# Two-layer model: gated attention, token mixing, convolution and feed-forward blocks

A Trainium2 kernel in raw Bass, and a series of changes to it. Each change is traced through the code, then its result is given.

The sync engine streams every weight slab in two halves into the four slots of `raw`; the scalar engine rounds each half into `w_hi`, and the vector engine subtracts to get the remainder in `w_lo`. The tensor engine multiplies a chunk into one of four PSUM banks `acc`, the scalar engine copies a low part out, and the vector engine adds the two into `sums` and hands that to the consumer: scaling (ahead of softmax or convolution) or the update of `x`. Operands of `mix_out` and `conv_out` lie in `mix`, one rounded half and one remainder half for each of 16 tiles. Order between engines, and within the vector engine, comes from counting semaphores, and `turn.at` gives the count for a static pass or for a pass of a `Fori` loop.

## The inputs

The reference program's inputs, by name, type and shape:

~~~text
x: float32 [1, 256, 2048]
ev_norm: float32 [1, 2048]
ev_w_in: float32 [1, 2048, 4632]
ev_q_gain: float32 [1, 128]
ev_k_gain: float32 [1, 3, 128]
ev_cmp_pe: float32 [1, 32, 128]
ev_cmp_k_w1: float32 [1, 32, 128, 128]
ev_cmp_k_w2: float32 [1, 128, 128]
ev_cmp_v_w1: float32 [1, 32, 128, 128]
ev_cmp_v_w2: float32 [1, 128, 128]
ev_gmlp_norm: float32 [1, 8, 128]
ev_gmlp_ws: float32 [1, 8, 128, 128]
ev_gmlp_b: float32 [1, 8, 128]
ev_w_out: float32 [1, 2048, 2048]
od_norm: float32 [1, 2048]
od_w_in: float32 [1, 2048, 6144]
od_conv_w: float32 [1, 3, 2048]
od_w_out: float32 [1, 2048, 2048]
ffn_norm: float32 [2, 2048]
ffn_w_in: float32 [2, 2048, 11264]
ffn_conv_w: float32 [2, 3, 5632]
ffn_conv_b: float32 [2, 5632]
ffn_w_down: float32 [2, 5632, 2048]
~~~

## The kernel

This version passes the check below. Parts that the changes do not touch are left out, as marked.

~~~python
from contextlib import ExitStack
import concourse.bass as bass
from concourse import mybir
F32 = mybir.dt.float32
F32R = mybir.dt.float32r
ACT = mybir.ActivationFunctionType
ALU = mybir.AluOpType
AX_X = mybir.AxisListType.X
P = 128
TOK = 256
D_MODEL = 2048
KT = D_MODEL // P
D_FF = 5632
FT = D_FF // P
HALF_FT = FT // 2
FF_SLAB_TILES = HALF_FT // 2
HEADS, KV, GROUP = 8, 2, 4
CMP_BLOCK, CMP_STRIDE = 32, 16
N_CMP = (TOK - CMP_BLOCK) // CMP_STRIDE + 1
CMP_PAD = 16
EPS = 1e-6
NEG = -1e30
SMALL = 1e-30
WIDE = KT * P
NARROW = FF_SLAB_TILES * P
AHEAD = 3
RING = 4
BANKS = 4
# ... lines 29 to 51 left out
STAGES = plan()
TOTAL = sum(st.slabs for st in STAGES.values())
# ... lines 54 to 59 left out
    def __init__(self, i=None, k=0):
        self.i, self.k = i, k
    def at(self, base, step):
        return base + step * self.k if self.i is None else self.i * step + base
def wait(eng, sem, value):
    if not isinstance(value, int) or value > 0:
        eng.wait_ge(sem, value)
def build(nc, io):
    with ExitStack() as ctx:
        def sb(name, shape, dt=F32):
            return ctx.enter_context(nc.sbuf_tensor(name, shape, dt))
        def sem(name):
            return ctx.enter_context(nc.semaphore(name))
# ... lines 73 to 95 left out
        with nc.sbuf_tensor("hidden", [P, HALF_FT, 2 * TOK], F32R) as hidden:
            pass
        mix = sb("mix", [P, KT, 2 * TOK], F32R)
        with nc.sbuf_tensor("kvc", [P, 4, TOK], F32) as kvc:
# ... lines 100 to 103 left out
        with nc.sbuf_tensor("blk", [P, CMP_BLOCK, KV * N_CMP], F32) as blk:
# ... lines 105 to 121 left out
        with nc.sbuf_tensor("w2", [P, 2, P], F32) as w2:
            w2k, w2v = w2[:, 0, :], w2[:, 1, :]
        vn = sb("vn", [P, 2, P])
        with nc.sbuf_tensor("hv", [P, KV, P], F32) as hv:
# ... lines 126 to 136 left out
        acc = [ctx.enter_context(nc.psum_tensor(f"acc{b}", [P, 512], F32)) for b in range(BANKS)]
        bank4, bank5, bank6, bank7 = (ctx.enter_context(nc.psum_tensor(f"bank{b}", [P, 512], F32)) for b in range(4, 8))
# ... lines 139 to 151 left out
        block = ctx.enter_context(nc.Block())
        def ring(slab):
            return slab % RING
        def blk_hl(which):
            n = CMP_BLOCK * 2 * KV * N_CMP
            flat = mix[:, :, :].rearrange("p k t -> p (k t)")
            return flat[:, which * n:(which + 1) * n].rearrange("p (l c) -> p l c", l=CMP_BLOCK)
        def ahead_width(stage, turn, slab):
            return stage.width if turn.i is not None else width_of(slab)
        def turns(eng, stage, per_turn, body):
# ... lines 162 to 168 left out
        def kn_chunk(t):
            i = K_CHUNKS.index(t)
            return kn[:, i // 2, i % 2, :]
        @block.sync
        def _(sp):
            def load_slab(stage, turn, j, src, step, src0):
                slab = turn.at(stage.slab0 + j, step)
                for half in range(2):
                    static = 2 * (stage.slab0 + j) + half
                    slot = static % RING
                    w = stage.width // 2
                    piece = turn.at(static - RING + 1, 2 * step)
                    wait(sp, s["lo_made"], piece)
                    sp.dma_start(raw[:, slot, 0:w], src(turn.at(src0 + j, step), half * w, w)).then_inc(raw_in[slot], 16)
                return slab
            def load_stage(stage, src, src0=0):
                first = stage.slabs % 2 + (0 if stage.slab0 else RING // 2)
                for j in range(first):
                    load_slab(stage, Turn(), j, src, 2, src0)
                with sp.Fori(0, (stage.slabs - first) // 2) as i:
                    for j in range(2):
                        load_slab(stage, Turn(i), first + j, src, 2, src0)
            def stream(name):
                t = io[name]
                def src(n, lo, w):
                    if isinstance(n, int):
                        return t[n, :, lo:lo + w]
                    return t[bass.ds(n, 1), :, lo:lo + w].rearrange("a p w -> (a p) w")
# ... lines 197 to 213 left out
            for quarter in range(4):
                k = KT // 4
                sp.wait_ge(s["x_updated"], done + (quarter + 1) * k)
                sp.dma_start(io["out"][quarter * k:(quarter + 1) * k].rearrange("k p t -> p k t"),
                             x[:, quarter * k:(quarter + 1) * k, :]).then_inc(s["out_stored"], 16)
            sp.wait_ge(s["out_stored"], 64)
        @block.gpsimd
        def _(pool):
            n_par = 0
            for dst, name in ((gains[:, :, :], "gains"), (ffn_cw[:, :, :, :], "ffn_cw"), (od_cw[:, :, :], "od_cw"),
                              (w2k, "w2k"), (w2v, "w2v"), (pe_t[:, :], "pe"), (q_gain[:, 0:1], "q_gain"),
                              (k_gain[:, :], "k_gain"), (g_gain[:, :], "g_gain")):
                pool.dma_start(dst, io[name]).then_inc(s["params_in"], 16)
                n_par += 1
            assert n_par == N_PARAMS
            pool.memset(ones[:, :], 1.0).then_inc(s["consts_made"], 1)
            pool.memset(ident[:, :], 1.0).then_inc(s["consts_made"], 1)
            pool.memset(causal[:, :], 0.0).then_inc(s["consts_made"], 1)
            pool.memset(cmp_neg[:, :, :], 0.0).then_inc(s["consts_made"], 1)
            pool.memset(cmp_keep[:, :, :], 1.0).then_inc(s["consts_made"], 1)
            pool.wait_ge(s["consts_made"], 5)
            pool.affine_select(out=ident[:, :], in_=ident[:, :], pattern=[[-1, P]], compare_op=ALU.is_equal,
                               fill=0.0, base=0, channel_multiplier=1).then_inc(s["consts_made"], 1)
            pool.affine_select(out=causal[:, P:TOK], in_=causal[:, P:TOK], pattern=[[-1, P]], compare_op=ALU.is_ge,
                               fill=NEG, base=0, channel_multiplier=1).then_inc(s["consts_made"], 1)
            for half in range(2):
                for dst, fill in ((cmp_neg, NEG), (cmp_keep, 0.0)):
                    pool.affine_select(out=dst[:, half, :], in_=dst[:, half, :], pattern=[[-CMP_STRIDE, CMP_PAD]],
                                       compare_op=ALU.is_ge, fill=fill, base=half * P - (CMP_BLOCK - 1),
                                       channel_multiplier=1).then_inc(s["consts_made"], 1)
            for g in range(HEADS):
                b = g % 2
                wait(pool, s["g_biased"], g - 1)
                pool.dma_start(ws[:, b, :], io["ws"][g]).then_inc(s["ws_in"], 16)
                pool.wait_ge(s["ws_in"], 16 * (g + 1))
                pool.dma_start(g_bias[:, b, :], io["g_bias"][g:g + 1, :].broadcast_to([P, P])).then_inc(s["bias_in"], 16)
                pool.wait_ge(s["bias_in"], 16 * (g + 1))
                pool.affine_select(out=ws[:, b, :], in_=ws[:, b, :], pattern=[[1, P]], compare_op=ALU.is_ge,
                                   fill=0.0, base=0, channel_multiplier=-1).then_inc(s["ws_masked"], 1)
        @block.tensor
        def _(pe):
# ... lines 255 to 262 left out
            def chunk(stage, turn, step, j, rhs, tiles, ready=None):
                c = stage.chunk0 + j
                bank = acc[c % BANKS]
                wait(pe, s["chunk_summed"], turn.at(c - BANKS + 1, step))
                n = stage.per_chunk
                for part in range(n):
                    slab = stage.slab0 + n * j + part
                    pe.wait_ge(s["lo_made"], turn.at(2 * (slab + 1), 2 * n * step))
                    for t in range(tiles):
                        k = part * tiles + t
                        if ready:
                            ready(k)
                        mm = tile_products(bank, ring(slab), t, rhs(k), TOK, k == 0, k == n * tiles - 1)
                    mm.then_inc(s["slab_used"], 1)
            def when_x_split(norm):
                def ready(k):
                    if k == 0:
                        pe.wait_ge(s["x_split"], norm * KT + KT - 4)
                    if k >= KT - 4:
                        pe.wait_ge(s["x_split"], norm * KT + k + 1)
# ... lines 283 to 288 left out
            def x_tile(k):
                return xn[:, k, :]
            def mix_tile(k):
                return mix[:, k, :]
# ... lines 293 to 317 left out
            for which in range(2):
# ... lines 319 to 322 left out
                for part in range(2):
                    slab = cp.slab0 + 2 * which + part
                    pe.wait_ge(s["lo_made"], 2 * (slab + 1))
                    for t in range(KT):
                        pos = part * KT + t
# ... lines 328 to 340 left out
                for g in range(KV):
                    mm = pe.matmul(bank7[:, g * P:(g + 1) * P], hv[:, g, :], w2v, start=True, stop=True)
                mm.then_inc(s["vc_made"], 1)
            pe.wait_ge(s["aux_read"], 9)
            hd = STAGES["heads"]
            def heads_turn(turn):
                def head(j, k=0):
                    return turn.at(j + 1 + k, GROUP)
                def bank_of(t):
                    return acc[(hd.chunk0 + t) % BANKS]
                def mean_square(j):
                    pe.wait_ge(s["q_squared"], head(j))
                    for half in range(2):
                        mm = pe.matmul(bank_of(j)[:, half:half + 1], sq[:, j % 2, half * P:(half + 1) * P], ones[:, 0:1],
                                       start=True, stop=True)
                    mm.then_inc(s["q_ms_made"], 1)
# ... lines 357 to 372 left out
                def turn_probs(j):
                    pe.wait_ge(s["probs_scaled"], head(j))
                    if j:
                        pe.wait_ge(s["head_rounded"], turn.at(2 * j, 2 * GROUP))
                    for b in range(2):
                        pe.transpose(bank7[:, b * TOK:b * TOK + P], p0[:, b, :], ident[:, :])
# ... lines 379 to 411 left out
                for t in range(3 * GROUP):
# ... lines 413 to 417 left out
                    for step, j in todo.get(t, []):
                        step(j)
                pe.wait_ge(s["head_rounded"], turn.at(2 * GROUP, 2 * GROUP))
                pe.wait_ge(s["g_biased"], head(3))
            with pe.Fori(0, KV) as g:
                heads_turn(Turn(g))
            def out_projection(stage, base):
                def ready(k):
                    if k == 0:
                        pe.wait_ge(s["mix_split"], base + KT)
                for j in range(BANKS):
                    chunk(stage, Turn(), BANKS, j, mix_tile, KT, ready if j == 0 else None)
                with pe.Fori(1, KT // BANKS) as i:
                    for j in range(BANKS):
                        chunk(stage, Turn(i), BANKS, j, mix_tile, KT)
            out_projection(STAGES["mix_out"], 0)
            for layer in range(2):
                if layer:
                    st = STAGES["conv_in"]
                    for j in range(12):
                        chunk(st, Turn(), 12, j, x_tile, KT, when_x_split(2) if j == 0 else None)
                        if j == 0:
                            sum_of_squares(2)
                    with pe.Fori(1, st.chunks // 12) as i:
                        for j in range(12):
                            chunk(st, Turn(i), 12, j, x_tile, KT)
                    out_projection(STAGES["conv_out"], KT)
                for half in range(2):
                    st = STAGES["up", layer, half]
                    if half == 0:
                        for j in range(BANKS):
                            chunk(st, Turn(), BANKS, j, x_tile, KT, when_x_split(1 + 2 * layer) if j == 0 else None)
                            if j == 0:
# ... lines 451 to 456 left out
                    def ready(k):
                        if k == 0:
                            pe.wait_ge(s["h_split"], base + HALF_FT - 4)
                        if k >= HALF_FT - 4:
                            pe.wait_ge(s["h_split"], base + k + 1)
                    for j in range(BANKS):
                        chunk(st, Turn(), BANKS, j, lambda k: hidden[:, k, :], FF_SLAB_TILES, ready if j == 0 else None)
# ... lines 464 to 467 left out
        def _(act):
            def round_slab(stage, turn, j, step):
# ... lines 470 to 474 left out
                round_at(turn, static, step, w)
            def round_at(turn, static, step, w):
                h = w // 2
                wait(act, s["slab_used"], turn.at(static - RING + 1, step))
                for half in range(2):
                    piece = 2 * static + half
                    slot = piece % RING
                    act.wait_ge(raw_in[slot], turn.at(16 * (piece // RING + 1), 16 * step // 2))
                    act.activation(w_hi[:, ring(static), half * h:(half + 1) * h], raw[:, slot, 0:h], ACT.Copy).then_inc(s["hi_made"], 1)
            def copy_lo(stage, turn, j, step, per_turn=None):
                c = stage.chunk0 + j
# ... lines 486 to 497 left out
            def root_mean(norm):
                act.wait_ge(s["norm_summed"], norm + 1)
                act.activation(rms[:, :], bank4[:, 0:TOK], ACT.Sqrt, bias=eps[:, :], scale=1.0 / D_MODEL).then_inc(s["rms_made"], 1)
# ... lines 501 to 524 left out
            for t in range(kv.slabs):
# ... lines 526 to 531 left out
                if t in K_CHUNKS:
                    act.wait_ge(s["kv_scaled"], t + 1)
                    wait(act, s["aux_made"], t - 4 if K_CHUNKS.index(t) >= 2 else 0)
                    act.activation(sq[:, K_CHUNKS.index(t) % 2, :], kn_chunk(t), ACT.Square).then_inc(s["k_squared"], 1)
                if t == GATE_CHUNK:
# ... lines 537 to 539 left out
            for t in range(cp.slabs):
# ... lines 541 to 543 left out
                if t % 2:
                    which = t // 2
                    act.wait_ge(s["slab_used"], cp.slab0 + t + 1)
                    n = KV * N_CMP
                    wait(act, s["cmp_sum"], which)
                    act.activation(prod[:, 0:n], (bank4, bank5)[which][:, n:2 * n], ACT.Copy).then_inc(s["cmp_lo"], 1)
                    act.wait_ge(s["cmp_sum"], which + 1)
                    dst = (hk, hv)[which][:, :, 0:N_CMP]
                    act.activation(dst, sums[:, 0:n].rearrange("p (g n) -> p g n", g=KV), ACT.Gelu_apprx_tanh).then_inc(s["cmp_gelu"], 1)
            act.wait_ge(s["kc_copied"], 1)
            act.activation(kct[:, 1, :], kct[:, 0, :], ACT.Square).then_inc(s["kc_squared"], 1)
            act.wait_ge(s["kc_ms"], 1)
            act.activation(kct[:, 2, :], bank6[:, 0:KV * CMP_PAD], ACT.Sqrt, bias=eps[:, :], scale=1.0 / P).then_inc(s["kc_rms"], 1)
            act.wait_ge(s["vc_made"], 1)
            act.activation(vtok[:, :, 0, :], bank7[:, 0:KV * P].rearrange("p (g f) -> p g f", g=KV), ACT.Copy).then_inc(s["vc_copied"], 1)
            hd = STAGES["heads"]
            def heads_turn(turn):
                def head(j, k=0):
                    return turn.at(j + 1 + k, GROUP)
                def bank_of(t):
                    return acc[(hd.chunk0 + t) % BANKS]
                def q_root(j):
                    act.wait_ge(s["q_ms_made"], head(j))
                    act.activation(q_rms[:, j, :], bank_of(j)[:, 0:2], ACT.Sqrt, bias=eps[:, :], scale=1.0 / P).then_inc(s["q_rms_made"], 1)
                def exponentials(j):
                    act.wait_ge(s["max_scaled"], head(j))
                    for half in range(2):
                        act.activation(pc[:, half, :], pc[:, half, :], ACT.Exp, bias=stat[:, 1, half, 0:1],
                                       scale=q_r[:, j, half:half + 1])
                        for b in range(2):
                            src = (p0, p1)[half][:, b, :]
                            e = act.activation(src, src, ACT.Exp, bias=stat[:, 1, half, 1 + b:2 + b],
                                               scale=q_r[:, j, half:half + 1], accum_out=stat[:, 2, half, 1 + b:2 + b])
                    e.then_inc(s["exp_done"], 1)
                def copy_turned(j):
                    act.wait_ge(s["turned"], head(j))
                    act.activation(pt0[:, :, :].rearrange("p b t -> p (b t)"), bank7[:, :], ACT.Copy).then_inc(s["turned_a"], 1)
                def v_root(j):
                    act.wait_ge(s["v_centred"], head(j))
                    for half in range(2):
                        e = act.activation(v_act[:, half * P:(half + 1) * P], vn[:, half, :], ACT.Square,
                                           accum_out=vstd[:, 2, half:half + 1])
                    e.then_inc(s["v_squared"], 1)
                    act.wait_ge(s["v_squared"], head(j))
                    act.activation(vstd[:, 0, :], vstd[:, 2, :], ACT.Sqrt, bias=eps[:, :], scale=1.0 / P).then_inc(s["v_std"], 1)
                todo = {1: [(q_root, 0)], 2: [(exponentials, 0), (q_root, 1)], 3: [(q_root, 2)],
                        4: [(q_root, 3), (copy_turned, 0), (exponentials, 1)], 5: [(v_root, 0)],
                        6: [(copy_turned, 1), (exponentials, 2)], 7: [(v_root, 1)],
                        8: [(copy_turned, 2), (exponentials, 3)], 9: [(v_root, 2)],
                        10: [(copy_turned, 3)], 11: [(v_root, 3)]}
                for t in range(3 * GROUP):
                    round_slab(hd, turn, t, 3 * GROUP)
                    copy_lo(hd, turn, t, 3 * GROUP)
                    if t < GROUP:
                        act.wait_ge(s["q_scaled"], head(t))
                        if t >= 2:
                            act.wait_ge(s["q_ms_made"], head(t - 2))
                        act.activation(sq[:, t % 2, :], cvc[:, t % 2, :], ACT.Square).then_inc(s["q_squared"], 1)
                    elif t % 2 == 0:
                        j = (t - GROUP) // 2
                        act.wait_ge(s["v_scaled"], head(j))
                        act.activation(v_act[:, :], scaled[:, :], ACT.Gelu_apprx_tanh).then_inc(s["v_gelu"], 1)
                    else:
                        j = (t - GROUP) // 2
                        act.wait_ge(s["u_scaled"], head(j))
                        act.activation(u_act[:, :], prod[:, :], ACT.Gelu_apprx_tanh).then_inc(s["u_gelu"], 1)
                    for step, j in todo.get(t, []):
                        step(j)
            with act.Fori(0, KV) as g:
                heads_turn(Turn(g))
            def out_projection(stage, norm, updated):
                def body(turn):
                    for j in range(BANKS):
                        for p in range(stage.per_chunk):
                            round_slab(stage, turn, stage.per_chunk * j + p, stage.per_chunk * BANKS)
                        copy_lo(stage, turn, j, BANKS)
                        if norm is not None:
                            square_x(norm * KT, turn, j, BANKS, updated)
                turns(act, stage, BANKS * stage.per_chunk, body)
            out_projection(STAGES["mix_out"], 1, 0)
            for layer in range(2):
# ... lines 625 to 627 left out
                    def body(turn):
                        for j in range(12):
                            round_slab(st, turn, j, 12)
                            copy_lo(st, turn, j, 12)
# ... lines 632 to 634 left out
                for half in range(2):
# ... lines 636 to 638 left out
                    def body(turn):
                        for j in range(4):
                            round_slab(st, turn, j, 4)
                            copy_lo(st, turn, j, 4)
                            if j % 2:
                                act.wait_ge(s["conv_c"], turn.at(pair0 + KT * layer + j // 2 + 1, 2))
                                f = turn.at(tile0 + j // 2, 2)
                                bias = ffn_cw[:, layer, f, 3:4] if isinstance(f, int) else \
                                    ffn_cw[:, layer, bass.ds(f, 1), 3:4].rearrange("p a b -> p (a b)")
                                act.activation(sil[:, j // 2, :], cvc[:, j // 2, :], ACT.Silu, bias=bias).then_inc(s["silu_done"], 1)
                    turns(act, st, 4, body)
                    out_projection(STAGES["down", layer, half], 2 if half == 1 and layer == 0 else None,
                                   (1 if layer == 0 else 4) * KT + half * KT)
        @block.vector
        def _(dve):
# ... lines 654 to 658 left out
            def subtract_at(turn, static, step, w):
                h = w // 2
                for half in range(2):
                    piece = 2 * static + half
                    dve.wait_ge(s["hi_made"], turn.at(piece + 1, 2 * step))
                    part = slice(half * h, (half + 1) * h)
                    dve.tensor_tensor(w_lo[:, ring(static), part], raw[:, piece % RING, 0:h],
                                      w_hi[:, ring(static), part].bitcast(F32), ALU.subtract).then_inc(s["lo_made"], 1)
                if half:
                    dve.wait_ge(s["lo_made"], turn.at(2 * static + 1, 2 * step))
            def sum_chunk(stage, turn, j, step):
                c = stage.chunk0 + j
                dve.wait_ge(s["lo_copied"], turn.at(c + 1, step))
                dve.tensor_tensor(sums[:, :], acc[c % BANKS][:, 0:TOK], lo_part[:, c % 2, :], ALU.add).then_inc(s["chunk_summed"], 1)
                dve.wait_ge(s["chunk_summed"], turn.at(c + 1, step))
                return sums[:, :]
            def tile_of(t, tile):
                return t[:, tile, :] if isinstance(tile, int) else t[:, bass.ds(tile, 1), :].rearrange("p a t -> p (a t)")
            def split_x(norm, turn, j, step):
# ... lines 678 to 680 left out
                hl = tile_of(xn, tile)
                dve.tensor_scalar(hl[:, 0:TOK], tile_of(x, tile), gain, None, ALU.mult).then_inc(s["x_rounded"], 1)
                dve.wait_ge(s["x_rounded"], turn.at(first + 1, step))
                dve.scalar_tensor_tensor(hl[:, TOK:2 * TOK], tile_of(x, tile), gain, hl[:, 0:TOK].bitcast(F32),
                                         ALU.mult, ALU.subtract).then_inc(s["x_split"], 1)
                dve.wait_ge(s["x_squared"], turn.at(first + 1, step))
                wait(dve, s["ssq_added"], turn.at(first, step))
                dve.tensor_tensor(ssq[:, :], ssq[:, :], sq[:, j % 2, :], ALU.add).then_inc(s["ssq_added"], 1)
            def inverse_rms(norm):
                dve.wait_ge(s["rms_made"], norm + 1)
                dve.reciprocal(rstd[:, :], rms[:, :]).then_inc(s["rstd_made"], 1)
                dve.memset(ssq[:, :], 0.0).then_inc(s["ssq_cleared"], 1)
                dve.wait_ge(s["rstd_made"], norm + 1)
                dve.wait_ge(s["ssq_cleared"], norm + 1)
            def conv3(src, weight, dst, count, step_value):
                dve.tensor_scalar(cva[:, :], src[:, 2:TOK + 2], weight(2), None, ALU.mult).then_inc(s["conv_a"], 1)
                dve.wait_ge(s["conv_a"], step_value)
                dve.scalar_tensor_tensor(cvb[:, :], src[:, 1:TOK + 1], weight(1), cva[:, :], ALU.mult, ALU.add).then_inc(s["conv_b"], 1)
                dve.wait_ge(s["conv_b"], step_value)
                dve.scalar_tensor_tensor(dst, src[:, 0:TOK], weight(0), cvb[:, :], ALU.mult, ALU.add).then_inc(s["conv_c"], 1)
            dve.memset(gp[:, :, 0:2], 0.0).then_inc(s["pads_made"], 1)
            dve.memset(ssq[:, :], 0.0).then_inc(s["pads_made"], 1)
            dve.memset(hk[:, :, :], 0.0).then_inc(s["pads_made"], 1)
            dve.memset(hv[:, :, :], 0.0).then_inc(s["pads_made"], 1)
            dve.memset(pcp[:, :, :], 0.0).then_inc(s["pads_made"], 1)
            dve.memset(stat[:, 3, :, :], EPS).then_inc(s["pads_made"], 1)
            dve.wait_ge(s["pads_made"], N_PADS)
            for a in range(AHEAD):
# ... lines 709 to 711 left out
            dve.wait_ge(s["consts_made"], N_CONSTS)
            dve.tensor_scalar(q_gain[:, 1:2], q_gain[:, 0:1], float(P) ** -0.5, None, ALU.mult).then_inc(s["qg_made"], 1)
            for n in range(KT):
                split_x(0, Turn(), n, 1)
            kv = STAGES["kv"]
            def after_aux(t):
                if t in K_CHUNKS:
# ... lines 719 to 723 left out
                    dve.scalar_tensor_tensor(kn_chunk(t), kn_chunk(t), k_gain[:, 1 + b:2 + b], sil[:, 1, :],
                                             ALU.mult, ALU.mult).then_inc(s["k_normed"], 1)
            def make_blocks(which):
                src = kvc[:, 2 * which:2 * which + 2, :].rearrange("p g (m b) -> p b g m", b=CMP_STRIDE)
# ... lines 728 to 738 left out
            for t in range(kv.slabs):
# ... lines 740 to 751 left out
                if t in V_CHUNKS and V_CHUNKS.index(t) >= 2:
                    dve.wait_ge(s["aux_made"], V_CHUNKS[V_CHUNKS.index(t) - 2] - 3)
                dve.tensor_tensor(dst, total, rstd[:, :], ALU.mult).then_inc(s["kv_scaled"], 1)
                if t in (1, 3):
                    dve.wait_ge(s["kv_scaled"], t + 1)
# ... lines 757 to 772 left out
            dve.wait_ge(s["kc_recip"], 1)
            dve.scalar_tensor_tensor(kcn[:, :], kct[:, 0, :], k_gain[:, 0:1], kcn[:, :], ALU.mult, ALU.mult).then_inc(s["kc_normed"], 1)
            dve.wait_ge(s["vc_copied"], 1)
            dve.wait_ge(s["aux_read"], 9)
            hd = STAGES["heads"]
            def split_mix(src, tile, count):
                hl = tile_of(mix, tile)
                dve.tensor_copy(hl[:, 0:TOK], src).then_inc(s["mix_rounded"], 1)
                dve.wait_ge(s["mix_rounded"], count)
                return dve.tensor_tensor(hl[:, TOK:2 * TOK], src, hl[:, 0:TOK].bitcast(F32), ALU.subtract)
            def heads_turn(turn):
                def head(j, k=0):
                    return turn.at(j + 1 + k, GROUP)
                def bank_of(t):
                    return acc[(hd.chunk0 + t) % BANKS]
                def q_inverse(j):
                    dve.wait_ge(s["q_rms_made"], head(j))
                    dve.reciprocal(q_r[:, j, :], q_rms[:, j, :]).then_inc(s["q_recip"], 1)
                def softmax(j):
                    dve.wait_ge(s["scores_made"], head(j))
                    dve.wait_ge(s["q_recip"], head(j))
                    dve.tensor_tensor(p0[:, :, :], bank5[:, 0:2 * P].rearrange("p (b t) -> p b t", b=2),
                                      causal[:, P:TOK].unsqueeze(1).broadcast_to([P, 2, P]), ALU.add).then_inc(s["masked"], 1)
                    dve.tensor_tensor(p1[:, :, :], bank6[:, :].rearrange("p (b t) -> p b t", b=2),
                                      causal[:, :].unsqueeze(1).broadcast_to([P, 2, TOK]), ALU.add).then_inc(s["masked"], 1)
                    dve.tensor_tensor(pc[:, :, :], bank5[:, 2 * P:2 * P + 2 * CMP_PAD].rearrange("p (b t) -> p b t", b=2),
                                      cmp_neg[:, :, :], ALU.add).then_inc(s["masked"], 1)
                    dve.wait_ge(s["masked"], turn.at(3 * (j + 1), 3 * GROUP))
                    dve.tensor_reduce(stat[:, 0, 0, 1:3], p0[:, :, :], AX_X, ALU.max, negate=True).then_inc(s["maxed"], 1)
                    dve.tensor_reduce(stat[:, 0, 1, 1:3], p1[:, :, :], AX_X, ALU.max, negate=True).then_inc(s["maxed"], 1)
                    dve.tensor_reduce(stat[:, 0, :, 0:1].rearrange("p a b -> p (a b)"), pc[:, :, :], AX_X, ALU.max, negate=True).then_inc(s["maxed"], 1)
                    dve.wait_ge(s["maxed"], turn.at(3 * (j + 1), 3 * GROUP))
                    dve.scalar_tensor_tensor(stat[:, 1, :, :], stat[:, 0, :, :], -NEG / 10, q_r[:, j, :].unsqueeze(2).broadcast_to([P, 2, 3]),
                                             ALU.min, ALU.mult).then_inc(s["max_scaled"], 1)
                    dve.wait_ge(s["exp_done"], head(j))
                    dve.tensor_tensor(pc[:, :, :], pc[:, :, :], cmp_keep[:, :, :], ALU.mult).then_inc(s["cmp_masked"], 1)
                    dve.wait_ge(s["cmp_masked"], head(j))
                    dve.tensor_reduce(stat[:, 2, :, 0:1].rearrange("p a b -> p (a b)"), pc[:, :, :], AX_X, ALU.add).then_inc(s["cmp_summed"], 1)
                    dve.wait_ge(s["cmp_summed"], head(j))
                    dve.tensor_scalar(stat[:, 0, :, :], stat[:, 2, :, :], SMALL, None, ALU.max).then_inc(s["sum_floored"], 1)
                    dve.wait_ge(s["sum_floored"], head(j))
                    dve.reciprocal(stat[:, 1, :, :], stat[:, 0, :, :]).then_inc(s["sum_recip"], 1)
                    dve.wait_ge(s["sum_recip"], head(j))
                    gate = gates[:, :, bass.ds(turn.at(j, GROUP), 1), :].rearrange("p a h b -> p a (h b)")
                    dve.tensor_tensor(stat[:, 0, :, :], stat[:, 1, :, :], gate, ALU.mult).then_inc(s["weight_made"], 1)
                    dve.wait_ge(s["weight_made"], head(j))
                    for half in range(2):
# ... lines 820 to 824 left out
                def copy_turned(j):
                    dve.wait_ge(s["turned"], head(j))
                    dve.tensor_copy(pt1[:, :, :].rearrange("p b t -> p (b t)"), bank4[:, :]).then_inc(s["turned_b"], 1)
                def take_head(j):
                    dve.wait_ge(s["head_made"], head(j))
                    hl = tile_of(mix, turn.at(j, GROUP))
                    dve.tensor_copy(hl[:, 0:TOK], bank7[:, 0:TOK]).then_inc(s["head_rounded"], 1)
                    dve.wait_ge(s["head_rounded"], turn.at(2 * j + 1, 2 * GROUP))
                    dve.tensor_tensor(hl[:, TOK:2 * TOK], bank7[:, 0:TOK], hl[:, 0:TOK].bitcast(F32), ALU.subtract).then_inc(s["head_rounded"], 1)
                def norm_values(j):
                    dve.wait_ge(s["v_turned"], head(j))
# ... lines 836 to 838 left out
                    dve.wait_ge(s["v_summed"], head(j))
                    dve.tensor_scalar(mv[:, 1, :], mv[:, 0, :], 1.0 / P, None, ALU.mult).then_inc(s["v_mean"], 1)
                    dve.wait_ge(s["v_mean"], head(j))
                    for half in range(2):
                        e = dve.tensor_scalar(vn[:, half, :], bank[:, half * P:(half + 1) * P], mv[:, 1, half:half + 1],
                                              None, ALU.subtract)
                    e.then_inc(s["v_centred"], 1)
                    dve.wait_ge(s["v_std"], head(j))
                    dve.reciprocal(vstd[:, 1, :], vstd[:, 0, :]).then_inc(s["v_recip"], 1)
                    dve.wait_ge(s["v_recip"], head(j))
                    for half in range(2):
                        e = dve.tensor_scalar(vn[:, half, :], vn[:, half, :], vstd[:, 1, half:half + 1], None, ALU.mult)
                    e.then_inc(s["v_normed"], 1)
                def take_group(j):
                    dve.wait_ge(s["g_mixed"], head(j))
                    if j == 0:
                        dve.wait_ge(s["bias_in"], turn.at(16, 16 * GROUP))
                    else:
                        dve.wait_ge(s["bias_in"], turn.at(16 * (j + 1), 16 * GROUP))
                    bank = bank_of(GROUP + 2 * j)
                    gain = g_gain[:, bass.ds(turn.at(j, GROUP), 1)]
                    dve.scalar_tensor_tensor(cva[:, :].rearrange("p (a t) -> p a t", a=2), bank[:, 0:TOK].rearrange("p (a t) -> p a t", a=2),
                                             gain, g_bias[:, j % 2, :].unsqueeze(1).broadcast_to([P, 2, P]),
                                             ALU.mult, ALU.add).then_inc(s["g_biased"], 1)
                    dve.wait_ge(s["g_biased"], head(j))
                    dve.wait_ge(s["u_gelu"], head(j))
                    dve.tensor_tensor(cvb[:, :], cva[:, :], u_act[:, :], ALU.mult).then_inc(s["g_prod"], 1)
                    dve.wait_ge(s["g_prod"], head(j))
                    split_mix(cvb[:, :], turn.at(HEADS + j, GROUP), head(j)).then_inc(s["mix_split"], 1)
                todo = {1: [(q_inverse, 0)], 2: [(softmax, 0), (q_inverse, 1)], 3: [(q_inverse, 2)],
                        4: [(q_inverse, 3), (copy_turned, 0), (softmax, 1)], 5: [(take_head, 0), (norm_values, 0)],
# ... lines 870 to 873 left out
                for t in range(3 * GROUP):
                    subtract_slab(hd, turn, t, 3 * GROUP)
                    total = sum_chunk(hd, turn, t, 3 * GROUP)
                    if t < GROUP:
                        dve.tensor_tensor(cvc[:, t % 2, :], total, rstd[:, :], ALU.mult).then_inc(s["q_scaled"], 1)
                        dve.wait_ge(s["q_scaled"], head(t))
                        dve.tensor_scalar(qn[:, t, :], cvc[:, t % 2, :], q_gain[:, 1:2], None, ALU.mult).then_inc(s["q_gained"], 1)
                    elif t % 2 == 0:
                        dve.tensor_tensor(scaled[:, :], total, rstd[:, :], ALU.mult).then_inc(s["v_scaled"], 1)
                    else:
                        dve.tensor_tensor(prod[:, :], total, rstd[:, :], ALU.mult).then_inc(s["u_scaled"], 1)
                    for step, j in todo.get(t, []):
                        step(j)
            with dve.Fori(0, KV) as g:
                heads_turn(Turn(g))
            dve.wait_ge(s["head_rounded"], 2 * HEADS)
            for _ in range(1):
                dve.tensor_copy(cva[:, 0:1], cvb[:, 0:1]).then_inc(s["mix_split"], KT - HEADS)
            def out_projection(stage, norm, updated):
                def body(turn):
                    for j in range(BANKS):
                        for p in range(stage.per_chunk):
                            subtract_slab(stage, turn, stage.per_chunk * j + p, stage.per_chunk * BANKS)
                        total = sum_chunk(stage, turn, j, BANKS)
                        tile = turn.at(j, BANKS)
                        dve.tensor_tensor(tile_of(x, tile), tile_of(x, tile), total, ALU.add).then_inc(s["x_updated"], 1)
                        dve.wait_ge(s["x_updated"], turn.at(updated + j + 1, BANKS))
                        if norm is not None:
                            split_x(norm, turn, j, BANKS)
                turns(dve, stage, BANKS * stage.per_chunk, body)
            out_projection(STAGES["mix_out"], 1, 0)
            for layer in range(2):
                if layer:
                    inverse_rms(2)
                    st = STAGES["conv_in"]
                    def body(turn):
                        for j in range(12):
                            subtract_slab(st, turn, j, 12)
                            total = sum_chunk(st, turn, j, 12)
                            n, kind = j // 3, j % 3
                            done = turn.at(n + 1, 4)
                            tile = turn.at(n, 4)
                            if kind == 0:
                                dve.tensor_tensor(prod[:, :], total, rstd[:, :], ALU.mult).then_inc(s["c_scaled"], 1)
                            elif kind == 1:
                                dve.tensor_tensor(scaled[:, :], total, rstd[:, :], ALU.mult).then_inc(s["b_in_scaled"], 1)
                                dve.wait_ge(s["c_scaled"], done)
                                dve.wait_ge(s["b_in_scaled"], done)
                                dve.tensor_tensor(gp[:, n % 2, 2:TOK + 2], prod[:, :], scaled[:, :], ALU.mult).then_inc(s["cx_made"], 1)
                                dve.wait_ge(s["cx_made"], done)
                                def weight(tap):
                                    if isinstance(tile, int):
                                        return od_cw[:, tile, tap:tap + 1]
                                    return od_cw[:, bass.ds(tile, 1), tap:tap + 1].rearrange("p a b -> p (a b)")
                                conv3(gp[:, n % 2, :], weight, cvc[:, n % 2, :], None, turn.at(2 * HALF_FT + n + 1, 4))
                            else:
                                dve.tensor_tensor(scaled[:, :], total, rstd[:, :], ALU.mult).then_inc(s["b_scaled"], 1)
                                dve.wait_ge(s["b_scaled"], done)
                                dve.wait_ge(s["conv_c"], turn.at(2 * HALF_FT + n + 1, 4))
                                dve.tensor_tensor(cva[:, :], cvc[:, n % 2, :], scaled[:, :], ALU.mult).then_inc(s["bc_made"], 1)
                                dve.wait_ge(s["bc_made"], done)
                                split_mix(cva[:, :], tile, turn.at(HEADS + n + 1, 4)).then_inc(s["mix_split"], 1)
                    turns(dve, st, 12, body)
                    out_projection(STAGES["conv_out"], 3, 3 * KT)
                inverse_rms(1 + 2 * layer)
                for half in range(2):
# ... lines 940 to 942 left out
                    def body(turn):
                        for j in range(4):
                            subtract_slab(st, turn, j, 4)
                            total = sum_chunk(st, turn, j, 4)
                            n = j // 2
                            done = turn.at(pair0 + n + 1, 2)
                            f = turn.at(tile0 + n, 2)
                            if j % 2 == 0:
                                dve.tensor_tensor(gp[:, n, 2:TOK + 2], total, rstd[:, :], ALU.mult).then_inc(s["gate_scaled"], 1)
                                dve.wait_ge(s["gate_scaled"], done)
                                def weight(tap):
                                    if isinstance(f, int):
                                        return ffn_cw[:, layer, f, tap:tap + 1]
                                    return ffn_cw[:, layer, bass.ds(f, 1), tap:tap + 1].rearrange("p a b -> p (a b)")
                                conv3(gp[:, n, :], weight, cvc[:, n, :], None, turn.at(pair0 + KT * layer + n + 1, 2))
                            else:
                                dve.tensor_tensor(scaled[:, :], total, rstd[:, :], ALU.mult).then_inc(s["up_scaled"], 1)
                                dve.wait_ge(s["up_scaled"], done)
                                dve.wait_ge(s["silu_done"], done)
                                dve.tensor_tensor(prod[:, :], scaled[:, :], sil[:, n, :], ALU.mult).then_inc(s["h_made"], 1)
                                dve.wait_ge(s["h_made"], done)
                                hl = tile_of(hidden, turn.at(n, 2))
                                dve.tensor_copy(hl[:, 0:TOK], prod[:, :]).then_inc(s["h_rounded"], 1)
                                dve.wait_ge(s["h_rounded"], done)
                                dve.tensor_tensor(hl[:, TOK:2 * TOK], prod[:, :], hl[:, 0:TOK].bitcast(F32),
                                                  ALU.subtract).then_inc(s["h_split"], 1)
                    turns(dve, st, 4, body)
                    out_projection(STAGES["down", layer, half], 2 if half == 1 and layer == 0 else None,
                                   (1 if layer == 0 else 4) * KT + half * KT)
K_CHUNKS = [4, 5, 8, 9]
V_CHUNKS = [6, 7, 10, 11]
GATE_CHUNK = 12
N_PARAMS = 9
N_CONSTS = 11
N_PADS = 6
def kernel(x, ev_norm, ev_w_in, ev_q_gain, ev_k_gain, ev_cmp_pe, ev_cmp_k_w1, ev_cmp_k_w2, ev_cmp_v_w1, ev_cmp_v_w2,
# ... lines 979 to 1042 left out
    io = {n: nc.dram_tensor(f"in_{n}", a.shape, F32, kind="ExternalInput").ap() for n, a in arrays.items()}
    io["out"] = nc.dram_tensor("out_x", (KT, P, TOK), F32, kind="ExternalOutput").ap()
# ... lines 1045 to 1049 left out
~~~

## The check

Each version is built for the chip and then run in the instruction-level simulator with its race detector on. The run must end, and the outputs must be finite and agree with the reference within bounds. A version can fail by a data race (a PSUM bank conflict among them), a semaphore race, a deadlock, NaN or inf, wrong values, a read of memory that it has not written, or a refusal by the build. The simulator fills memory that was never written with NaN and refuses most reads of bytes that still belong to an earlier tile.

## Change 1, to the kernel above

~~~diff
--- before.py
+++ after.py
@@ -664,8 +664,7 @@
                     part = slice(half * h, (half + 1) * h)
                     dve.tensor_tensor(w_lo[:, ring(static), part], raw[:, piece % RING, 0:h],
                                       w_hi[:, ring(static), part].bitcast(F32), ALU.subtract).then_inc(s["lo_made"], 1)
-                if half:
-                    dve.wait_ge(s["lo_made"], turn.at(2 * static + 1, 2 * step))
+                dve.wait_ge(s["lo_made"], turn.at(2 * static + 1, 2 * step))
             def sum_chunk(stage, turn, j, step):
                 c = stage.chunk0 + j
                 dve.wait_ge(s["lo_copied"], turn.at(c + 1, step))
@@ -802,8 +801,8 @@
                     dve.tensor_reduce(stat[:, 0, 1, 1:3], p1[:, :, :], AX_X, ALU.max, negate=True).then_inc(s["maxed"], 1)
                     dve.tensor_reduce(stat[:, 0, :, 0:1].rearrange("p a b -> p (a b)"), pc[:, :, :], AX_X, ALU.max, negate=True).then_inc(s["maxed"], 1)
                     dve.wait_ge(s["maxed"], turn.at(3 * (j + 1), 3 * GROUP))
-                    dve.scalar_tensor_tensor(stat[:, 1, :, :], stat[:, 0, :, :], -NEG / 10, q_r[:, j, :].unsqueeze(2).broadcast_to([P, 2, 3]),
-                                             ALU.min, ALU.mult).then_inc(s["max_scaled"], 1)
+                    dve.tensor_tensor(stat[:, 1, :, :], stat[:, 0, :, :], q_r[:, j, :].unsqueeze(2).broadcast_to([P, 2, 3]),
+                                      ALU.mult).then_inc(s["max_scaled"], 1)
                     dve.wait_ge(s["exp_done"], head(j))
                     dve.tensor_tensor(pc[:, :, :], pc[:, :, :], cmp_keep[:, :, :], ALU.mult).then_inc(s["cmp_masked"], 1)
                     dve.wait_ge(s["cmp_masked"], head(j))
~~~

The change makes the final `lo_made` wait in `subtract_at` unconditional and, in `softmax`, replaces the clamp-and-multiply that fills `stat[:, 1, :, :]` with a plain multiply by `q_r`. Two things are to be checked: whether the `lo_made` wait runs at the same point with the same count, and whether `exponentials` leaves finite values in `pc` for rows that `cmp_neg` masks entirely.

In `subtract_at` the test `if half:` stands after `for half in range(2):`, where `half` is 1. The old wait was therefore issued on every call, and the new line issues it at the same point with the same count `2 * static + 1`. This place holds.

`cmp_neg` gets `NEG` wherever row + `half * P` - 31 - 16 × column is negative, so in half 0 rows 0 to 30 are masked in all 16 columns. Adding -1e30 swallows the scores: such a row of `pc` is -1e30 throughout, and `negate=True` makes its `stat[:, 0, 0, 0:1]` 1e30. The old `min` with `-NEG / 10` cut that to 1e29, so the exponent was -9e29 times `q_r` and the exponential 0.

Now the bias is 1e30 times `q_r` rounded to fp32. The Trainium skill's ScalarE page gives scale × in + bias as one fused multiply-add with a single rounding, so the exact product leaves the bias's rounding error, up to 6e-8 of 1e30 × `q_r`. Over 31 rows rounding goes both ways; where it went up, `ACT.Exp` overflows and `pc` holds inf.

Verdict: it produces NaN or inf.

Result: the version produced NaN or inf.

~~~text
NonfiniteError: dt.float32@pc_set:[[32, 128], [1, 16]]_acted has 256 nonfinite elements, 12.5%
~~~

## Change 2, to the kernel above

~~~diff
--- before.py
+++ after.py
@@ -172,7 +172,6 @@
         @block.sync
         def _(sp):
             def load_slab(stage, turn, j, src, step, src0):
-                slab = turn.at(stage.slab0 + j, step)
                 for half in range(2):
                     static = 2 * (stage.slab0 + j) + half
                     slot = static % RING
@@ -180,7 +179,6 @@
                     piece = turn.at(static - RING + 1, 2 * step)
                     wait(sp, s["lo_made"], piece)
                     sp.dma_start(raw[:, slot, 0:w], src(turn.at(src0 + j, step), half * w, w)).then_inc(raw_in[slot], 16)
-                return slab
             def load_stage(stage, src, src0=0):
                 first = stage.slabs % 2 + (0 if stage.slab0 else RING // 2)
                 for j in range(first):
@@ -344,8 +342,8 @@
             pe.wait_ge(s["aux_read"], 9)
             hd = STAGES["heads"]
             def heads_turn(turn):
-                def head(j, k=0):
-                    return turn.at(j + 1 + k, GROUP)
+                def head(j):
+                    return turn.at(j + 1, GROUP)
                 def bank_of(t):
                     return acc[(hd.chunk0 + t) % BANKS]
                 def mean_square(j):
@@ -421,16 +419,16 @@
                 pe.wait_ge(s["g_biased"], head(3))
             with pe.Fori(0, KV) as g:
                 heads_turn(Turn(g))
-            def out_projection(stage, base):
+            def out_projection(stage, split):
                 def ready(k):
                     if k == 0:
-                        pe.wait_ge(s["mix_split"], base + KT)
+                        pe.wait_ge(s["mix_split"], split)
                 for j in range(BANKS):
                     chunk(stage, Turn(), BANKS, j, mix_tile, KT, ready if j == 0 else None)
                 with pe.Fori(1, KT // BANKS) as i:
                     for j in range(BANKS):
                         chunk(stage, Turn(i), BANKS, j, mix_tile, KT)
-            out_projection(STAGES["mix_out"], 0)
+            out_projection(STAGES["mix_out"], HEADS)
             for layer in range(2):
                 if layer:
                     st = STAGES["conv_in"]
@@ -441,7 +439,7 @@
                     with pe.Fori(1, st.chunks // 12) as i:
                         for j in range(12):
                             chunk(st, Turn(i), 12, j, x_tile, KT)
-                    out_projection(STAGES["conv_out"], KT)
+                    out_projection(STAGES["conv_out"], HEADS + KT)
                 for half in range(2):
                     st = STAGES["up", layer, half]
                     if half == 0:
@@ -558,8 +556,8 @@
             act.activation(vtok[:, :, 0, :], bank7[:, 0:KV * P].rearrange("p (g f) -> p g f", g=KV), ACT.Copy).then_inc(s["vc_copied"], 1)
             hd = STAGES["heads"]
             def heads_turn(turn):
-                def head(j, k=0):
-                    return turn.at(j + 1 + k, GROUP)
+                def head(j):
+                    return turn.at(j + 1, GROUP)
                 def bank_of(t):
                     return acc[(hd.chunk0 + t) % BANKS]
                 def q_root(j):
@@ -692,11 +690,11 @@
                 dve.memset(ssq[:, :], 0.0).then_inc(s["ssq_cleared"], 1)
                 dve.wait_ge(s["rstd_made"], norm + 1)
                 dve.wait_ge(s["ssq_cleared"], norm + 1)
-            def conv3(src, weight, dst, count, step_value):
+            def conv3(src, weight, dst, done):
                 dve.tensor_scalar(cva[:, :], src[:, 2:TOK + 2], weight(2), None, ALU.mult).then_inc(s["conv_a"], 1)
-                dve.wait_ge(s["conv_a"], step_value)
+                dve.wait_ge(s["conv_a"], done)
                 dve.scalar_tensor_tensor(cvb[:, :], src[:, 1:TOK + 1], weight(1), cva[:, :], ALU.mult, ALU.add).then_inc(s["conv_b"], 1)
-                dve.wait_ge(s["conv_b"], step_value)
+                dve.wait_ge(s["conv_b"], done)
                 dve.scalar_tensor_tensor(dst, src[:, 0:TOK], weight(0), cvb[:, :], ALU.mult, ALU.add).then_inc(s["conv_c"], 1)
             dve.memset(gp[:, :, 0:2], 0.0).then_inc(s["pads_made"], 1)
             dve.memset(ssq[:, :], 0.0).then_inc(s["pads_made"], 1)
@@ -886,9 +884,6 @@
                         step(j)
             with dve.Fori(0, KV) as g:
                 heads_turn(Turn(g))
-            dve.wait_ge(s["head_rounded"], 2 * HEADS)
-            for _ in range(1):
-                dve.tensor_copy(cva[:, 0:1], cvb[:, 0:1]).then_inc(s["mix_split"], KT - HEADS)
             def out_projection(stage, norm, updated):
                 def body(turn):
                     for j in range(BANKS):
@@ -925,7 +920,7 @@
                                     if isinstance(tile, int):
                                         return od_cw[:, tile, tap:tap + 1]
                                     return od_cw[:, bass.ds(tile, 1), tap:tap + 1].rearrange("p a b -> p (a b)")
-                                conv3(gp[:, n % 2, :], weight, cvc[:, n % 2, :], None, turn.at(2 * HALF_FT + n + 1, 4))
+                                conv3(gp[:, n % 2, :], weight, cvc[:, n % 2, :], turn.at(2 * HALF_FT + n + 1, 4))
                             else:
                                 dve.tensor_tensor(scaled[:, :], total, rstd[:, :], ALU.mult).then_inc(s["b_scaled"], 1)
                                 dve.wait_ge(s["b_scaled"], done)
@@ -954,7 +949,7 @@
                                     if isinstance(f, int):
                                         return ffn_cw[:, layer, f, tap:tap + 1]
                                     return ffn_cw[:, layer, bass.ds(f, 1), tap:tap + 1].rearrange("p a b -> p (a b)")
-                                conv3(gp[:, n, :], weight, cvc[:, n, :], None, turn.at(pair0 + KT * layer + n + 1, 2))
+                                conv3(gp[:, n, :], weight, cvc[:, n, :], turn.at(pair0 + KT * layer + n + 1, 2))
                             else:
                                 dve.tensor_tensor(scaled[:, :], total, rstd[:, :], ALU.mult).then_inc(s["up_scaled"], 1)
                                 dve.wait_ge(s["up_scaled"], done)
~~~

The change drops the one-column `tensor_copy` that topped up `mix_split` and the `head_rounded` wait before it, sets the PE's `mix_split` thresholds to `HEADS` and `HEADS + KT`, and trims unused names. Two things are to be checked: whether each threshold is reached only after the last `split_mix` it covers, and whether the head tiles of `mix` are still complete before `out_projection` reads them.

`take_group` raises `mix_split` once per head, GROUP × KV = 8 = `HEADS` times, and `conv_in` raises it once per tile, 16 = `KT` times. Without the copy the count is 8 after the heads and 24 at the end. The ninth increment needs `conv_in` chunks, which the PE issues only after `mix_out`, so 8 means all eight groups. 24 is the total, so `conv_out` waits for all 16 tiles. The increment sits on the subtract that `split_mix` returns, issued after the `mix_rounded` wait, so both halves of a tile are then written.

The head tiles 0 to 7 come from `take_head`, two `head_rounded` increments each, 16 in all. The PE itself ends each turn with `pe.wait_ge(s["head_rounded"], turn.at(2 * GROUP, 2 * GROUP))`, which is 8 and then 16, ahead of `out_projection` in its own stream. The head tiles are complete without the deleted vector wait.

The deleted copy wrote only `cva[:, 0:1]`, and `conv3` overwrites all of `cva` before reading it. Both printed `conv3` calls pass the same counts as before.

Verdict: it passes the check.

Result: the version passed the check.

## Change 3, to the kernel above

This one passes the check and is taken as given; a later change starts from it.

~~~diff
--- before.py
+++ after.py
@@ -664,8 +664,7 @@
                     part = slice(half * h, (half + 1) * h)
                     dve.tensor_tensor(w_lo[:, ring(static), part], raw[:, piece % RING, 0:h],
                                       w_hi[:, ring(static), part].bitcast(F32), ALU.subtract).then_inc(s["lo_made"], 1)
-                if half:
-                    dve.wait_ge(s["lo_made"], turn.at(2 * static + 1, 2 * step))
+                dve.wait_ge(s["lo_made"], turn.at(2 * static + 1, 2 * step))
             def sum_chunk(stage, turn, j, step):
                 c = stage.chunk0 + j
                 dve.wait_ge(s["lo_copied"], turn.at(c + 1, step))
~~~

## Change 4, on top of change 2

~~~diff
--- before.py
+++ after.py
@@ -779,8 +779,8 @@
                 dve.wait_ge(s["mix_rounded"], count)
                 return dve.tensor_tensor(hl[:, TOK:2 * TOK], src, hl[:, 0:TOK].bitcast(F32), ALU.subtract)
             def heads_turn(turn):
-                def head(j, k=0):
-                    return turn.at(j + 1 + k, GROUP)
+                def head(j):
+                    return turn.at(j + 1, GROUP)
                 def bank_of(t):
                     return acc[(hd.chunk0 + t) % BANKS]
                 def q_inverse(j):
@@ -845,7 +845,8 @@
                     dve.reciprocal(vstd[:, 1, :], vstd[:, 0, :]).then_inc(s["v_recip"], 1)
                     dve.wait_ge(s["v_recip"], head(j))
                     for half in range(2):
-                        e = dve.tensor_scalar(vn[:, half, :], vn[:, half, :], vstd[:, 1, half:half + 1], None, ALU.mult)
+                        e = dve.tensor_scalar(vn[:, half, :], bank[:, half * P:(half + 1) * P], mv[:, half, 0:1],
+                                              vstd[:, 1, half:half + 1], ALU.subtract, ALU.mult)
                     e.then_inc(s["v_normed"], 1)
                 def take_group(j):
                     dve.wait_ge(s["g_mixed"], head(j))
~~~

The change computes the normalised `vn` in `norm_values` from `bank` with a subtract and a multiply in one instruction, instead of scaling the centred `vn`, and drops an unused argument of `head`. Two things are to be checked: whether `mv[:, half, 0:1]` holds the mean of that half, and whether `bank` still holds the head's values until `v_normed` is signalled.

`dve.tensor_scalar(mv[:, 1, :], mv[:, 0, :], 1.0 / P, None, ALU.mult)` makes row 1 of `mv` the means of the sums in row 0, and the centring reads `mv[:, 1, half:half + 1]`. The middle index thus chooses sum or mean, and the last index chooses the half. The new operand `mv[:, half, 0:1]` exchanges the two. For half 0 it is `mv[:, 0, 0:1]`, the sum, 128 times the mean; for half 1 it is `mv[:, 1, 0:1]`, the mean of half 0. Neither use is correct.

The centring has read `bank` once, and the new instructions read it again before the second of them raises `v_normed`. The `v_std` wait puts the write of `vn` after the squares of `v_root`. With `bank` intact, the first place decides alone.

`v_act` is a Gelu output, whose mean is not zero. `vstd` still comes from the correctly centred `vn`, so half 0 is displaced by 127 means over the deviation, and half 1 by the difference of two means. These values pass through the token mixing into `cvb`, `mix` and `x`, so the output is wrong.

Verdict: it gives wrong values.

Result: the version gave wrong values.

~~~text
output 0 (1, 256, 2048): relative error 2.968e+00 (under 2e-2 is asked for); farthest at (0, 125, 1827): 14956.3955078125 for 104.78955078125
~~~

## Change 5, on top of change 3

~~~diff
--- before.py
+++ after.py
@@ -664,7 +664,6 @@
                     part = slice(half * h, (half + 1) * h)
                     dve.tensor_tensor(w_lo[:, ring(static), part], raw[:, piece % RING, 0:h],
                                       w_hi[:, ring(static), part].bitcast(F32), ALU.subtract).then_inc(s["lo_made"], 1)
-                dve.wait_ge(s["lo_made"], turn.at(2 * static + 1, 2 * step))
             def sum_chunk(stage, turn, j, step):
                 c = stage.chunk0 + j
                 dve.wait_ge(s["lo_copied"], turn.at(c + 1, step))
@@ -801,8 +800,8 @@
                     dve.tensor_reduce(stat[:, 0, 1, 1:3], p1[:, :, :], AX_X, ALU.max, negate=True).then_inc(s["maxed"], 1)
                     dve.tensor_reduce(stat[:, 0, :, 0:1].rearrange("p a b -> p (a b)"), pc[:, :, :], AX_X, ALU.max, negate=True).then_inc(s["maxed"], 1)
                     dve.wait_ge(s["maxed"], turn.at(3 * (j + 1), 3 * GROUP))
-                    dve.scalar_tensor_tensor(stat[:, 1, :, :], stat[:, 0, :, :], -NEG / 10, q_r[:, j, :].unsqueeze(2).broadcast_to([P, 2, 3]),
-                                             ALU.min, ALU.mult).then_inc(s["max_scaled"], 1)
+                    dve.tensor_tensor(stat[:, 1, :, :], stat[:, 0, :, :], q_r[:, j, :].unsqueeze(2).broadcast_to([P, 2, 3]),
+                                      ALU.mult).then_inc(s["max_scaled"], 1)
                     dve.wait_ge(s["exp_done"], head(j))
                     dve.tensor_tensor(pc[:, :, :], pc[:, :, :], cmp_keep[:, :, :], ALU.mult).then_inc(s["cmp_masked"], 1)
                     dve.wait_ge(s["cmp_masked"], head(j))
~~~

The change deletes the `lo_made` wait at the end of `subtract_at` and, in `softmax`, replaces the clamp-and-multiply that fills `stat[:, 1, :, :]` with a plain multiply by `q_r`. Two things are to be checked: whether the remaining waits order every access to `w_lo` and `raw`, and whether `exponentials` leaves finite values in `pc` for rows that `cmp_neg` masks entirely.

Every subtraction still raises `lo_made`. The sync engine refills a slot of `raw` only after that count, and the PE reads `w_lo` at `2 * (slab + 1)`. Reuse of `w_lo` is covered too: `round_at` waits for `slab_used` before it raises `hi_made`, for which the subtraction waits. This place holds.

In `pc`, rows 0 to 30 of half 0 are wholly -1e30. The bias becomes 1e30 × `q_r` rounded, and by the Trainium skill's ScalarE page the single-rounding multiply-add leaves its rounding error, which overflows Exp where positive. That fault lies in the heads, after the kv stage.

The deleted wait also ordered `sums`. In the kv loop `dve.tensor_tensor(dst, total, rstd[:, :], ALU.mult)` reads it, and the `kv_scaled` wait comes for `t in (1, 3)`, not 0. The subtractions wait for `hi_made`, and `sum_chunk` waits for `lo_copied` before writing `sums` at t = 1; neither counts that read. By the skill's VectorE page one intervening op removes even a stale read-after-write, and two subtractions intervene, so harm on a chip is not to be expected; the race detector still reports the write.

Verdict: it fails with a data race.

Result: the version failed with a data race.

~~~text
RaceCondition: Single-core race (core 0)
WRITE(sums) without proper synchronization with prior op READ(sums) which is DVE instruction #67, but this WRITE is only synchronized with DVE instructions through #66.
Prior Instruction I-8336 : DVE TensorTensor wait:S[chunk_summed]>=1 out=[dt.float32@kvc_set:[[1024, 128], [1, 256]]] in=[dt.float32@sums_set:[[256, 128], [1, 256]], dt.float32@rstd_set:[[256, 128], [1, 256]]] op=AluOpType.mult  update:S[kv_scaled]++1
Current Instruction I-8342 : DVE TensorTensor wait:S[lo_copied]>=2 out=[dt.float32@sums_set:[[256, 128], [1, 256]]] in=[dt.float32@acc1_set:[[512, 128], [1, 256]], dt.float32@lo_part_set+256:[[512, 128], [1, 256]]] op=AluOpType.add  update:S[chunk_summed]++1
~~~
